# A change to a kernel

A Trainium2 kernel in raw Bass. Each change is traced through the code before it is run; then its result is given, and at the end why.

## The inputs

From the reference program:

~~~python
D_MODEL = 1024
BATCH = 1
SEQ = 256
DEPTH = 2
CHUNK = 64
Q_BLOCK = 128
N_A_LAYERS = DEPTH // 2
N_B_LAYERS = DEPTH - N_A_LAYERS
CONV_WIDTH = 31
N_HEADS = 8
QK_NOPE_DIM = 128
QK_ROPE_DIM = 64
QK_DIM = QK_NOPE_DIM + QK_ROPE_DIM
V_HEAD_DIM = 128
KV_LORA_RANK = D_MODEL // 4
Q_LORA_RANK = 3 * KV_LORA_RANK // 2
ROPE_THETA = 10000.0
SOFTMAX_SCALE = QK_DIM ** -0.5
N_GROUPS = 4
EXPERTS_PER_GROUP = 8
N_EXPERTS = N_GROUPS * EXPERTS_PER_GROUP
TOP_K_IN_GROUP = 2
D_EXPERT = D_MODEL // 2
EPS = 1e-6
MASK_VALUE = -1e30
kernel_name = "conv_mla_yoco_hier_moe_block"
_drawn_inputs = setup_inputs
def setup_inputs(seed: int = 0) -> dict:
    key = jax.random.key(seed)
    ks = iter(jax.random.split(key, 40))
    def nrm(shape, scale):
        return jax.random.normal(next(ks), shape, jnp.float32) * scale
    def gain(shape):
        return 1.0 + nrm(shape, 0.05)
    D, NA, NB, L = D_MODEL, N_A_LAYERS, N_B_LAYERS, DEPTH
    x = nrm((BATCH, SEQ, D), 1.0)
    offsets = jax.random.randint(next(ks), (BATCH, 1), 0, 64) * CHUNK
    positions = (jnp.arange(SEQ, dtype=jnp.int32)[None, :] + offsets).astype(jnp.int32)
    return {
        "x": x,
        "positions": positions,
        "a_norm_g": gain((NA, D)),
        "a_pw1_w": nrm((NA, D, 2 * D), D ** -0.5),
        "a_pw1_b": nrm((NA, 2 * D), 0.01),
        "a_dw_w": nrm((NA, CONV_WIDTH, D), CONV_WIDTH ** -0.5),
        "a_dw_b": nrm((NA, D), 0.01),
        "a_ln_g": gain((NA, D)),
        "a_ln_b": nrm((NA, D), 0.01),
        "a_pw2_w": nrm((NA, D, D), D ** -0.5),
        "a_pw2_b": nrm((NA, D), 0.01),
        "kv_norm_g": gain((D,)),
        "w_dkv": nrm((D, KV_LORA_RANK), D ** -0.5),
        "kv_latent_g": gain((KV_LORA_RANK,)),
        "w_kr": nrm((D, QK_ROPE_DIM), D ** -0.5),
        "w_ukv": nrm((KV_LORA_RANK, N_HEADS * (QK_NOPE_DIM + V_HEAD_DIM)), KV_LORA_RANK ** -0.5),
        "k_norm_g": gain((QK_DIM,)),
        "b_norm_g": gain((NB, D)),
        "w_dq": nrm((NB, D, Q_LORA_RANK), D ** -0.5),
        "q_latent_g": gain((NB, Q_LORA_RANK)),
        "w_uq": nrm((NB, Q_LORA_RANK, N_HEADS * QK_DIM), Q_LORA_RANK ** -0.5),
        "q_norm_g": gain((NB, QK_DIM)),
        "w_o": nrm((NB, N_HEADS * V_HEAD_DIM, D), (N_HEADS * V_HEAD_DIM) ** -0.5),
        "ffn_norm_g": gain((L, D)),
        "w_group": nrm((L, D, N_GROUPS), D ** -0.5),
        "b_group": nrm((L, N_GROUPS), 0.01),
        "w_router": nrm((L, D, N_EXPERTS), D ** -0.5),
        "b_router": nrm((L, N_EXPERTS), 0.01),
        "w_gate_up": nrm((L, N_EXPERTS, D, 2 * D_EXPERT), D ** -0.5),
        "w_down": nrm((L, N_EXPERTS, D_EXPERT, D), D_EXPERT ** -0.5),
    }
def setup_inputs(seed=0):
    import zlib
    import numpy as np
    out = dict(_drawn_inputs(seed))
    spreads = {}
    factors = {'a_pw1_b': 4.057,
     'a_ln_b': 4.956,
     'a_pw2_b': 2.751,
     'kv_latent_g': 2.836,
     'k_norm_g': 4.324,
     'b_norm_g': 3.982,
     'q_latent_g': 3.818,
     'q_norm_g': 3.104,
     'b_group': 3.074,
     'b_router': 3.521}
    for name, (base, spread) in spreads.items():
        noise = np.random.default_rng([zlib.crc32(name.encode()), seed]).standard_normal(out[name].shape)
        drawn = base * np.exp(spread * noise) if base else spread * noise
        out[name] = jnp.asarray(drawn.astype(out[name].dtype))
    for name, factor in factors.items():
        out[name] = (out[name] * factor).astype(out[name].dtype)
    return out
~~~

## The kernel

This version passes the check below. Parts that the changes do not touch are left out, as marked.

~~~python
from contextlib import ExitStack
import numpy as np
import concourse.bass as bass
from concourse import mybir
ALU = mybir.AluOpType
ACT = mybir.ActivationFunctionType
F32 = mybir.dt.float32
F32R = mybir.dt.float32r
I32 = mybir.dt.int32
AX_X = mybir.AxisListType.X
P = 128
EPS = 1e-6
NEG = 1e30
CAP = 64
PAIR = 2 * CAP
ROPE_THETA = 10000.0
CHUNK = 64
GROUPS = 4
SPLIT = 5
def trunk_kernel(nc: bass.Bass, a, out):
    _, S, D = a["x"].shape
    L, NE, _, FF2 = a["w_gate_up"].shape
    F = FF2 // 2
    TT = S // P
    KD = D // P
    KF = F // P
    CW = a["a_dw_w"].shape[1]
    PAD = CW - 1
    RKV = a["w_dkv"].shape[1]
    RQ = a["w_dq"].shape[2]
    ROPE = a["w_kr"].shape[1]
    HR = ROPE // 2
    QK = a["k_norm_g"].shape[0]
    NOPE = QK - ROPE
    H = a["w_uq"].shape[2] // QK
    DV = a["w_o"].shape[1] // H
    EG = NE // GROUPS
    NR = GROUPS + NE
    PASSES = -(-S // CAP)
    PAIRS = NE // 2
    HALF = 512
    assert TT == 2 and D == 2 * HALF and NOPE == P and DV == P and PAIR == P and KF * P == F and NE == 32
    with ExitStack() as ctx:
        def sb(name, shape, dt=F32):
            return ctx.enter_context(nc.sbuf_tensor(name, shape, dt))
        def sem(name):
            return ctx.enter_context(nc.semaphore(name))
        bank = [ctx.enter_context(nc.psum_tensor(f"bank{i}", [P, HALF], F32)) for i in range(8)]
        UNIT = 4 * D
# ... lines 50 to 66 left out
        NC_ = PASSES * NE + 2
        ident = sb("ident", [P, P])
        upto = sb("upto", [P, P])
        ones = sb("ones", [P, P])
        both = sb("both", [P, CAP])
        eps_c = sb("eps_c", [P, 1])
        warm = sb("warm", [P, 1])
        cols = sb("cols", [P, P])
        dwT = sb("dwT", [P, KD, CW])
        iota_i = sb("iota_i", [P, CAP], I32)
        iota = sb("iota", [P, CAP])
        iota_m = sb("iota_m", [P, CAP])
        wr = sb("wr", [P, L, KD, NR])
        br = sb("br", [P, L, NR])
# ... lines 81 to 119 left out
        with ExitStack() as dense:
            def dense_sb(name, shape, dt=F32):
                return dense.enter_context(nc.sbuf_tensor(name, shape, dt))
            xT2 = dense_sb("xT2", [P, KD, S])
            arena = dense_sb("arena", [P, 16640])
        with ExitStack() as sparse:
            def moe_sb(name, shape, dt=F32):
                return sparse.enter_context(nc.sbuf_tensor(name, shape, dt))
            x_hi, x_lo = moe_sb("x_hi", [P, TT, D], F32R), moe_sb("x_lo", [P, TT, D], F32R)
            w_hi, w_lo = moe_sb("w_hi", [P, SPLIT, D], F32R), moe_sb("w_lo", [P, SPLIT, D], F32R)
            xs = moe_sb("xs", [P, 2, KD, PAIR], F32R)
            pick = moe_sb("pick", [P, TT, PAIR], F32R)
            y_hi, y_lo = moe_sb("y_hi", [P, D], F32R), moe_sb("y_lo", [P, D], F32R)
            pickT = moe_sb("pickT", [P, S], F32R)
        xg = xn[:, 0, :]
        u_rows = xn[:, 1, :]
        xT_flat = xT[:, :, :].rearrange("p k c -> p (k c)")
        n_hid = 2 * KF * PAIR
        hid = xT_flat[:, 0:n_hid].rearrange("p (s k c) -> p s k c", s=2, k=KF)
        sil = xT_flat[:, n_hid:n_hid + KF * CAP].rearrange("p (k c) -> p k c", k=KF)
        pw = xT_flat[:, n_hid + KF * CAP:n_hid + KF * CAP + TT * PAIR].rearrange("p (t c) -> p t c", t=TT)
        def view(offset, *shape):
            n = int(np.prod(shape))
            v = arena[:, offset:offset + n]
            if len(shape) == 1:
                return v
            if len(shape) == 2:
                return v.rearrange("p (a b) -> p a b", b=shape[1])
            return v.rearrange("p (a b c) -> p a b c", b=shape[1], c=shape[2])
# ... lines 149 to 152 left out
        N_PE = 2
        def diag(i):
            return view(8192 + i * P, P) if i < 56 else xT2[:, :, :].rearrange("p k c -> p (k c)")[:, (i - 56) * P:(i - 55) * P]
# ... lines 156 to 200 left out
        N_ROWS = row_at
        def col(name, k=0, n=1):
            return cols[:, spots[name] + k:spots[name] + k + n]
        def over(ap, n):
            return ap.unsqueeze(2).to_broadcast([P, ap.shape[1], n])
        def sc_junk(i, n):
            return arena[:, 9216 + i * HALF:9216 + i * HALF + n]
        def raw_at(c):
            return c + 4 * (c // 8)
        def head_block(n):
            kind, t, hg = n // 4, (n % 4) // 2, n % 2
            dst = (qTn, qTr, kTn, kTr)[kind]
            rot = kind % 2 == 1
            return (dst[0:ROPE if rot else P, 4 * hg:4 * hg + 4, t * P:(t + 1) * P], rot,
                    col("q_gn") if kind == 0 else col("k_gn"))
        def prob_bank(n):
            return (6, 7, 2, 3, 4, 5)[n]
        def wo_bank(j):
            return (6, 7, 2, 3)[j]
        def prob_block(n):
            if n < 2:
                return pT0[:, 4 * n:4 * n + 4, :]
            return pT1[:, 2 * (n - 2):2 * (n - 2) + 2, :, :].rearrange("p h k q -> p (h k) q")
# ... lines 224 to 233 left out
        xT2_ready = sem("xT2_ready")
        pw1_done, sg_ready, u_ready, u_zero = sem("pw1_done"), sem("sg_ready"), sem("u_ready"), sem("u_zero")
        tap_done, diag_ready, pe_conv_done = sem("tap_done"), sem("diag_ready"), sem("pe_conv_done")
        conv_done, mean_done, diff_ready = sem("conv_done"), sem("mean_done"), sem("diff_ready")
# ... lines 238 to 243 left out
        E = []
        for l in range(L):
            E.append({n: sem(f"{n}_{l}") for n in (
                "unit_in0", "unit_in1", "unit_in2", "unit_in3", "unit_in4", "unit_in5",
                "chunk_free", "hi_ready", "lo_ready", "pick_ready", "pw_ready", "g_done", "xg_ready", "xtr_done", "xhi_ready",
                "xs_ready", "u_ready", "sum_done", "silu_done", "hid_ready", "down_done", "pair_done", "y_ready",
                "back_done", "pickT_ready", "y_hi_ready", "s_done", "s_added")})
        w_c, w_uq, w_ukv, w_o = sem("w_c"), sem("w_uq"), sem("w_ukv"), sem("w_o")
# ... lines 252 to 265 left out
        def _(sp):
# ... lines 267 to 273 left out
            def unit_dma(l, u, ex):
                src = a["w_gate_up"][l] if u % 3 < 2 else a["w_down"][l]
                r0 = HALF if u % 3 == 1 else 0
                src = src[bass.ds(ex, 1), r0:r0 + HALF, :].rearrange("e (k p) c -> (e p) k c", p=P)
                sp.dma_start(unit_sb[u], src).then_inc(E[l][f"unit_in{u}"], 16)
            def experts(l, first):
# ... lines 280 to 296 left out
            def first_after_conv(u):
                if u < 4:
                    sp.wait_ge(pw1_done, 2 * (u + 1))
                if u == 4:
                    sp.wait_ge(pw2_done, 4)
# ... lines 302 to 312 left out
            def first_after_attention(u):
                if u == 0:
                    sp.wait_ge(qmm_done, 6)
                    sp.wait_ge(kvmm_done, 8)
                    sp.dma_start(gain, a["ffn_norm_g"][1:2].to_broadcast([P, D])).then_inc(gain_in, 16)
                if u == 4:
                    sp.wait_ge(wo_done, 4)
            experts(1, first_after_attention)
            out_t = out[0].rearrange("(t p) d -> p t d", p=P)
            for j in range(4):
                tt, hf = j // 2, j % 2
                sp.wait_ge(h_ready[4], j + 1)
                sp.dma_start(out_t[:, tt, hf * HALF:(hf + 1) * HALF], h[:, tt, hf * HALF:(hf + 1) * HALF]).then_inc(out_done, 16)
            sp.wait_ge(out_done, 64)
        @block.gpsimd
        def _(pool):
            nc.gpsimd.memset(ident[:, :], 0.0).then_inc(zeroed, 1)
            nc.gpsimd.memset(upto[:, :], 1.0).then_inc(zeroed, 1)
            nc.gpsimd.memset(mask[:, :], 0.0).then_inc(zeroed, 1)
            nc.gpsimd.memset(both[:, :], 0.0).then_inc(zeroed, 1)
            pool.wait_ge(zeroed, 4)
            nc.gpsimd.affine_select(out=ident[:, :], in_=ident[:, :], compare_op=ALU.not_equal, fill=1.0, base=0,
# ... lines 335 to 342 left out
            nc.gpsimd.memset(gate[:, :, :], 0.0).then_inc(const_ready, 1)
            nc.gpsimd.iota(iota_i[:, :], pattern=[[1, CAP]], base=0, channel_multiplier=0).then_inc(const_ready, 1)
            for half in range(2):
                nc.gpsimd.affine_select(out=both[:, :], in_=both[:, :], compare_op=ALU.not_equal, fill=1.0, base=-half * CAP,
                                        pattern=[[-1, CAP]], channel_multiplier=1).then_inc(const_ready, 1)
                pool.wait_ge(const_ready, 10 + half)
            nc.gpsimd.memset(u_sb[:, :, 0:PAD], 0.0).then_inc(u_zero, 1)
            pool.wait_ge(small_in, 16)
# ... lines 351 to 354 left out
        def _(act):
# ... lines 356 to 358 left out
            act.dma_start(inv_freq[:, :], a["inv_freq"].to_broadcast([P, HR])).then_inc(pos_in, 16)
            act.dma_start(pos_i[:, :], a["positions"][0].rearrange("(t p) -> p t", p=P), allow_slow_non_contiguous=True).then_inc(pos_in, 16)
            def norm(i):
                for t in range(TT):
                    if i == 0:
                        act.wait_ge(x_in, 16)
                        act.wait_ge(const_ready, 11)
                    else:
                        act.wait_ge(h_ready[i], 2 * t + 2)
                    nc.scalar.activation(xn[:, t, :], h[:, t, :], ACT.Square,
                                         accum_out=ss[:, t:t + 1]).then_inc(ssq, 1)
                act.wait_ge(ssq, 2 * i + 2)
                nc.scalar.activation(rms[:, 0:2], ss[:, 0:2], ACT.Sqrt, scale=1.0 / D, bias=eps_c[:, :]).then_inc(rms_ready, 1)
# ... lines 372 to 383 left out
            act.wait_ge(cols_ready, 1)
            diags = iter(range(N_PE * CW))
            for m in range(KD):
                act.wait_ge(pw1_done, m + 1)
                if m >= 2:
                    act.wait_ge(u_ready, m - 1)
                nc.scalar.activation(sg[:, m % 2, :], bank[4 + m % 4][:, S:2 * S], ACT.Sigmoid,
                                     bias=col("pw1_b", KD + m)).then_inc(sg_ready, 1)
                if m in (1, 3, 5):
                    for _ in range(-(-N_PE * CW // 3)):
                        if (i := next(diags, None)) is not None:
                            nc.scalar.activation(diag(i), ident[:, :], ACT.Copy,
                                                 scale=dwT[:, KD - N_PE + i // CW, i % CW:i % CW + 1]).then_inc(diag_ready, 1)
            for m in range(KD):
                act.wait_ge(diff_ready, m + 1)
                nc.scalar.activation(xT[:, m, :], cv[:, m, :], ACT.Square).then_inc(sq_ready, 1)
            act.wait_ge(var_done, 1)
            nc.scalar.activation(std_t, bank[1][:, 0:S], ACT.Sqrt, bias=eps_c[:, :]).then_inc(lstd_ready, 1)
            for m in range(KD):
                act.wait_ge(dn_ready, m + 1)
                nc.scalar.activation(cv[:, m, :], cv[:, m, :], ACT.Silu, scale=col("ln_g", m), bias=col("ln_b", m)).then_inc(c_ready, 1)
            def experts(l):
                e = E[l]
                norm(1 + 2 * l)
                def high(it, first, last):
                    for c in range(first, last):
                        if c % 4 == 0:
                            act.wait_ge(e[f"unit_in{c // 4 + c // 8}"], 16 * it + 16)
                        if c % 8 >= SPLIT:
                            act.wait_ge(e["chunk_free"], 16 * it + 8 + c - SPLIT + 1)
                        elif c % 8 < 8 - SPLIT:
                            act.wait_ge(e["chunk_free"], 16 * it + c + SPLIT + 1)
                        nc.scalar.copy(w_hi[:, c % 8 % SPLIT, :], raw[:, raw_at(c), :]).then_inc(e["hi_ready"], 1)
                def out_of(banks, dst, wait, n, done):
                    act.wait_ge(e[wait], n)
                    nc.scalar.copy(dst[:, 0:HALF], bank[banks][:, :])
                    nc.scalar.copy(dst[:, HALF:D], bank[banks + 1][:, :]).then_inc(e[done], 1)
                def gated_high(n):
                    act.wait_ge(e["pair_done"], n)
                    act.wait_ge(e["pickT_ready"], n)
                    for b in range(2):
                        ins = nc.scalar.activation(y_hi[:, b * HALF:(b + 1) * HALF], bank[2 + b][:, :], ACT.Copy, scale=gate_c[:, :])
                    ins.then_inc(e["y_hi_ready"], 1)
                def silu(n):
                    act.wait_ge(e["sum_done"], n)
                    nc.scalar.activation(sil[:, :, :], bank[0][:, 0:KF * CAP].rearrange("p (k c) -> p k c", k=KF),
                                         ACT.Silu).then_inc(e["silu_done"], 1)
                def tokens_high(n):
                    act.wait_ge(e["xtr_done"], n)
                    for b in range(2):
                        ins = nc.scalar.copy(xs[:, :, 4 * b:4 * b + 4, 0:CAP].rearrange("p s k c -> p k s c"),
                                             bank[4 + b][:, :].rearrange("p (k s c) -> p k s c", k=4, s=2))
                    ins.then_inc(e["xhi_ready"], 1)
                for t in range(TT):
                    act.wait_ge(xn_ready, 2 * (1 + l) + t + 1)
                    nc.scalar.copy(x_hi[:, t, :], xn[:, t, :]).then_inc(xh_ready, 1)
                act.wait_ge(gexp_in, l + 1)
                nc.scalar.activation(gex[:, :, :], gex[:, :, :], ACT.Exp).then_inc(gexp_ready, 1)
                high(0, 0, SPLIT - 1)
                act.wait_ge(eexp_in, l + 1)
                nc.scalar.activation(w2[:, :], w2[:, :], ACT.Exp).then_inc(eexp_ready, 1)
                high(0, SPLIT - 1, SPLIT)
                out_of(4, xg, "g_done", 1, "xg_ready")
                tokens_high(1)
                nc.scalar.activation(warm[:, :], eps_c[:, :], ACT.Silu)
                act.wait_ge(npairs_ready, l + 1)
                n_pairs = act.value_load(npairs_i[0:1, 0:1], min_val=PAIRS, max_val=PAIRS * PASSES)
                def pair(it):
                    gated_high(it + 1)
                    high(it, SPLIT, 8)
                    out_of(0, u_rows, "chunk_free", 16 * it + 16, "u_ready")
                    high(it, 8, 10)
                    silu(2 * it + 1)
                    act.wait_ge(e["back_done"], it + 1)
                    act.wait_ge(e["s_done"], 4 * it + 4)
                    nc.scalar.copy(gate_c[:, :], bank[4][:, S:S + 1])
                    nc.scalar.copy(pickT[:, :], bank[4][:, 0:S]).then_inc(e["pickT_ready"], 1)
                    high(it, 10, 16)
                    out_of(0, u_rows, "chunk_free", 16 * it + 24, "u_ready")
                    out_of(4, xg, "g_done", it + 2, "xg_ready")
                    silu(2 * it + 2)
                    tokens_high(it + 2)
                pair(0)
                with act.Fori(1, n_pairs) as it:
                    high(it, 0, SPLIT)
                    pair(it)
                gated_high(n_pairs + 1)
# ... lines 471 to 504 left out
            for t in range(TT):
                for ch in range(4):
                    act.wait_ge(kvmm_done, 4 * t + ch + 1)
                    src = bank[4 + ch][:, :].rearrange("p (h w d) -> p h w d", h=2, w=2)
                    for w in range(2):
                        i = t * H + 2 * ch + w
                        nc.scalar.activation(arena[:, 9216 + i * NOPE:9216 + (i + 1) * NOPE], src[:, w, 0, :], ACT.Square,
                                             accum_out=ss_h[:, 0, i:i + 1]).then_inc(kss_ready, 1)
                    nc.scalar.copy(k_tok[:, t, 2 * ch:2 * ch + 2, :], src[:, :, 0, :])
                    nc.scalar.copy(v_tok[:, t, 2 * ch:2 * ch + 2, :], src[:, :, 1, :]).then_inc(kv_evac, 1)
                act.wait_ge(kss_ready, (t + 1) * H)
                nc.scalar.activation(r_h[:, 0, t * H:(t + 1) * H], ss_h[:, 0, t * H:(t + 1) * H], ACT.Sqrt, scale=1.0 / QK,
                                     bias=ss_kr[:, t:t + 1]).then_inc(krms_ready, 1)
            for n in range(1, 16, 2):
                act.wait_ge(hd_tr, n + 1)
                dst, rot, g = head_block(n)
                if rot:
                    nc.scalar.copy(dst, bank[n % 8][0:ROPE, :].rearrange("p (h q) -> p h q", h=4)).then_inc(hd_act, 1)
                else:
                    nc.scalar.activation(dst, bank[n % 8][:, :].rearrange("p (h q) -> p h q", h=4), ACT.Copy,
                                         scale=g).then_inc(hd_act, 1)
            for t in range(TT):
# ... lines 527 to 531 left out
                for n in ((1,), (3, 5))[t]:
                    act.wait_ge(ptr_done, n + 1)
                    nc.scalar.copy(prob_block(n), bank[prob_bank(n)][:, :].rearrange("p (a q) -> p a q", a=4)).then_inc(pT_act, 1)
                act.wait_ge(o_done, 2 * t + 2)
                nc.scalar.copy(oT[:, 4:8, t * P:(t + 1) * P], bank[1][:, :].rearrange("p (h q) -> p h q", h=4)).then_inc(o_act, 1)
            experts(1)
        @block.tensor
        def _(pe):
# ... lines 540 to 546 left out
            def norm(i):
                for b in range(4):
                    t, kh = b // 2, b % 2
                    if i == 0:
                        pe.wait_ge(xn_ready, t + 1)
                    else:
                        pe.wait_ge(h_ready[i], b + 1)
                    for j in range(4):
                        k = 4 * kh + j
                        ins = nc.tensor.transpose(bank[b][:, j * P:(j + 1) * P], (xn if i == 0 else h)[:, t, k * P:(k + 1) * P], ident[:, :])
                    ins.then_inc(tr_done, 1)
# ... lines 558 to 560 left out
            for m in range(KD):
# ... lines 562 to 564 left out
                if m >= 4:
                    pe.wait_ge(u_ready, m - 3)
                for part in range(2):
                    for k in range(KD):
# ... lines 569 to 572 left out
            for i in range(N_PE * CW):
                m, w = KD - N_PE + i // CW, i % CW
                if w == 0:
                    pe.wait_ge(u_ready, m + 1)
                pe.wait_ge(diag_ready, i + 1)
                ins = nc.tensor.matmul(bank[2 + i // CW][:, 0:S], diag(i), u_sb[:, m, w:w + S], start=(w == 0), stop=(w == CW - 1))
# ... lines 579 to 588 left out
            pe.wait_ge(w_pw2, 16)
            pe.wait_ge(u_ready, KD)
            for k in range(KD):
                pe.wait_ge(c_ready, k + 1)
                for j in range(4):
                    t, hf = j // 2, j % 2
                    ins = nc.tensor.matmul(bank[4 + j][:, :], cv[:, k, t * P:(t + 1) * P],
                                           pw2_sb[:, k, hf * HALF:(hf + 1) * HALF], start=(k == 0), stop=(k == KD - 1))
                    if k == KD - 1:
                        ins.then_inc(pw2_done, 1)
            def experts(l):
                e = E[l]
                norm(1 + 2 * l)
                if l == 0:
                    pe.wait_ge(small2_in, 16 * (4 * L + 2))
                pe.wait_ge(xT_ready, 4 * (2 + 2 * l))
                for t in range(TT):
                    for k in range(KD):
                        ins = nc.tensor.matmul(bank[4][:, t * CAP:t * CAP + NR], xT[:, k, t * P:(t + 1) * P], wr[:, l, k, :],
                                               start=(k == 0), stop=(k == KD - 1))
                ins.then_inc(logits_done, 1)
                pe.wait_ge(mask_ready, l + 1)
                nc.tensor.matmul(bank[5][:, 0:NE], upto[:, :], picked[:, 0, :], start=True, stop=True)
                nc.tensor.matmul(bank[5][:, NE:2 * NE], ones[:, :], picked[:, 0, :], start=True, stop=False)
                nc.tensor.matmul(bank[5][:, NE:2 * NE], upto[:, :], picked[:, 1, :], start=False, stop=True).then_inc(pos_done, 1)
                nc.tensor.matmul(bank[6][:, 0:NE], ones[:, :], picked[:, 0, :], start=True, stop=False)
                nc.tensor.matmul(bank[6][:, 0:NE], ones[:, :], picked[:, 1, :], start=False, stop=True).then_inc(count_done, 1)
                def gather(n):
                    pe.wait_ge(e["pick_ready"], n)
                    for b in range(2):
                        for i, (t, part) in enumerate(((0, x_hi), (0, x_lo), (1, x_hi), (1, x_lo))):
                            ins = nc.tensor.matmul(bank[4 + b][:, :], pick[:, t, :], part[:, t, b * HALF:(b + 1) * HALF],
                                                   start=(i == 0), stop=(i == 3))
                    ins.then_inc(e["g_done"], 1)
                def tokens_across(n):
                    pe.wait_ge(e["xg_ready"], n)
                    for k in range(KD):
                        ins = nc.tensor.transpose(bank[4 + k // 4][:, (k % 4) * P:(k % 4 + 1) * P], xg[:, k * P:(k + 1) * P],
                                                  ident[:, :])
                    ins.then_inc(e["xtr_done"], 1)
                def gate_up(it, stationary, first, last):
                    for c in range(first, last):
                        pe.wait_ge(e["lo_ready"], 16 * it + c + 1)
                        for part in (w_hi, w_lo):
                            for b in range(2):
                                ins = nc.tensor.matmul(bank[b][:, :], stationary[:, c - first, :],
                                                       part[:, c % 8 % SPLIT, b * HALF:(b + 1) * HALF],
                                                       start=(c == first and part is w_hi), stop=(c == last - 1 and part is w_lo))
                        ins.then_inc(e["chunk_free"], 1)
                def down(s, done):
                    for k in range(KF):
                        for b in range(2):
                            ins = nc.tensor.matmul(bank[2 + b][:, :], hid[:, s, k, :], raw[:, 12 * s + 2 * KF + k, b * HALF:(b + 1) * HALF],
                                                   start=(s == 0 and k == 0), stop=(s == 1 and k == KF - 1))
                    ins.then_inc(done, 1)
                def add_parts(n):
                    pe.wait_ge(e["u_ready"], n)
                    for m in range(2 * KF):
                        ins = nc.tensor.matmul(bank[0][:, m * CAP:(m + 1) * CAP], u_rows[:, m * P:(m + 1) * P], both[:, :],
                                               start=True, stop=True)
                    ins.then_inc(e["sum_done"], 1)
                def scatter(j, it, added, base):
                    t, hf = j // 2, j % 2
                    if j == 0:
                        pe.wait_ge(e["y_ready"], it + 1)
                    if j >= 2:
                        pe.wait_ge(added, base + j - 1)
                    for y in (y_hi, y_lo):
                        ins = nc.tensor.matmul(bank[6 + j % 2][:, :], pickT[:, t * P:(t + 1) * P],
                                               y[:, hf * HALF:(hf + 1) * HALF], start=(y is y_hi), stop=(y is y_lo))
                    ins.then_inc(e["s_done"], 1)
                def way_back(n):
                    for t in range(TT):
                        nc.tensor.transpose(bank[4][:, t * P:(t + 1) * P], pick[:, t, :].bitcast(F32), ident[:, :])
                    pe.wait_ge(e["pw_ready"], n)
                    for t in range(TT):
                        ins = nc.tensor.matmul(bank[4][:, S:S + 1], pw[:, t, :], ones[:, 0:1], start=(t == 0), stop=(t == TT - 1))
                    ins.then_inc(e["back_done"], 1)
                pe.wait_ge(xsplit_ready, 2 * l + 2)
                gather(1)
                tokens_across(1)
                pe.wait_ge(npairs_ready, l + 1)
                n_pairs = pe.value_load(npairs_i[0:1, 0:1], min_val=PAIRS, max_val=PAIRS * PASSES)
                with pe.Fori(0, n_pairs) as it:
                    pe.wait_ge(e["xs_ready"], it + 1)
                    gate_up(it, xs[:, 0, :, :], 0, 8)
                    scatter(0, it, e["s_added"], 4 * it)
                    scatter(1, it, e["s_added"], 4 * it)
                    way_back(it + 1)
                    add_parts(2 * it + 1)
                    scatter(2, it, e["s_added"], 4 * it)
                    scatter(3, it, e["s_added"], 4 * it)
                    pe.wait_ge(e["unit_in2"], 16 * it + 16)
                    pe.wait_ge(e["hid_ready"], 2 * it + 1)
                    down(0, e["down_done"])
                    gate_up(it, xs[:, 1, :, :], 8, 16)
# ... lines 685 to 696 left out
            def latents_across(src, t_banks, n):
                for k in range(n):
                    for t in range(TT):
                        ins = nc.tensor.transpose(bank[t_banks + k // 2][:, (2 * (k % 2) + t) * P:(2 * (k % 2) + t + 1) * P],
                                                  src[:, t, k * P:(k + 1) * P], ident[:, :])
                    if k % 2 == 1 or k == n - 1:
                        ins.then_inc(ctr_done, 1)
# ... lines 704 to 720 left out
            for i in range(6):
# ... lines 722 to 727 left out
                for k in range(RQ // P):
                    ins = nc.tensor.matmul(bank[i % 4][:, :], cqT[:, k, t * P:(t + 1) * P],
                                           w_uq_sb[:, k, ch * HALF:(ch + 1) * HALF], start=(k == 0), stop=(k == RQ // P - 1))
                ins.then_inc(qmm_done, 1)
            pe.wait_ge(w_ukv, 16)
            pe.wait_ge(cT_ready, 3)
            for i in range(8):
# ... lines 735 to 737 left out
                for k in range(RKV // P):
                    ins = nc.tensor.matmul(bank[4 + i % 4][:, :], ckvT[:, k, t * P:(t + 1) * P],
                                           w_ukv_sb[:, k, ch * HALF:(ch + 1) * HALF], start=(k == 0), stop=(k == RKV // P - 1))
                ins.then_inc(kvmm_done, 1)
            pe.wait_ge(q_evac, 6)
# ... lines 743 to 759 left out
            for t in range(TT):
                nk = (t + 1) * P
                for hh in range(H):
                    b = hh // 4 if t == 0 else 2 + hh // 2
                    c = (hh % 4) * P if t == 0 else (hh % 2) * S
                    nc.tensor.matmul(bank[b][:, c:c + nk], qTn[:, hh, t * P:(t + 1) * P], kTn[:, hh, 0:nk], start=True, stop=False)
                    ins = nc.tensor.matmul(bank[b][:, c:c + nk], qTr[0:ROPE, hh, t * P:(t + 1) * P], kTr[0:ROPE, hh, 0:nk],
                                           start=False, stop=True)
                    if hh % (4 if t == 0 else 2) == (3 if t == 0 else 1):
                        ins.then_inc(sc_done, 1)
            for t in range(TT):
# ... lines 771 to 789 left out
                for hf in range(2):
                    for hh in range(H):
                        ins = nc.tensor.matmul(bank[wo_bank(2 * t + hf)][:, :], oT[:, hh, t * P:(t + 1) * P],
                                               w_o_sb[:, hh, hf * HALF:(hf + 1) * HALF], start=(hh == 0), stop=(hh == H - 1))
                    ins.then_inc(wo_done, 1)
            experts(1)
        @block.vector
        def _(dve):
            dve_n = [0]
            V = nc.vector
            def link(ins):
                dve_n[0] += 1
                ins.then_inc(dve_step, 1)
                dve.wait_ge(dve_step, dve_n[0])
            dve.wait_ge(const_ready, 11)
            link(V.tensor_copy(iota[:, :], iota_i[:, :]))
            V.tensor_scalar(iota_m[:, :], iota[:, :], -float(CAP), None, ALU.add)
            dve.wait_ge(cols_tr, 1)
            V.tensor_copy(cols[:, 0:N_ROWS], bank[7][:, 0:N_ROWS])
            V.tensor_copy(dwT[:, :, :], bank[7][:, P:P + KD * CW].rearrange("p (m w) -> p m w", m=KD)).then_inc(cols_ready, 1)
            dve.wait_ge(cols_ready, 1)
            def across(i, g):
                for b in range(4):
                    t, kh = b // 2, b % 2
                    dve.wait_ge(tr_done, 4 * i + b + 1)
                    V.tensor_tensor(xT[:, 4 * kh:4 * kh + 4, t * P:(t + 1) * P], bank[b][:, :].rearrange("p (k q) -> p k q", k=4),
                                    over(col(g, 4 * kh, 4), P), ALU.mult).then_inc(xT_ready, 1)
            def inverse_rms(i):
                dve.wait_ge(rms_ready, i + 1)
                V.reciprocal(rn[:, :], rms[:, 0:2]).then_inc(rn_ready, 1)
# ... lines 820 to 824 left out
            MAGIC = 1.5 * 2.0 ** 23
            TWO_PI = 2.0 * np.pi
# ... lines 827 to 842 left out
            PI_IN = float(np.nextafter(np.float32(np.pi), np.float32(0)))
            V.tensor_scalar(ang[:, :, :], ang[:, :, :], PI_IN, -PI_IN, ALU.min, ALU.max).then_inc(ang_ready, 1)
            dve.wait_ge(u_zero, 1)
            def glu(m):
                dve.wait_ge(sg_ready, m + 1)
                V.scalar_tensor_tensor(out=u_sb[:, m, PAD:PAD + S], in0=bank[4 + m % 4][:, 0:S], scalar=col("pw1_b", m),
                                       in1=sg[:, m % 2, :], op0=ALU.add, op1=ALU.mult).then_inc(u_ready, 1)
            taps, last_tap = 0, {}
            for m0 in range(0, KD - N_PE, 2):
                if m0 < KD - N_PE - 2:
                    glu(m0)
                    glu(m0 + 1)
                dve.wait_ge(u_ready, m0 + 2)
                for w in range(CW):
                    if m0 == KD - N_PE - 4 and w == 20:
# ... lines 858 to 885 left out
            for j in range(4):
                t, hf = j // 2, j % 2
                dve.wait_ge(pw2_done, j + 1)
                V.tensor_tensor(h[:, t, hf * HALF:(hf + 1) * HALF], bank[4 + j][:, :], h[:, t, hf * HALF:(hf + 1) * HALF],
                                ALU.add).then_inc(h_ready[1], 1)
            def experts(l):
# ... lines 892 to 899 left out
                def tokens_split(t):
                    dve.wait_ge(xh_ready, 2 * l + t + 1)
                    V.tensor_tensor(x_lo[:, t, :], xn[:, t, :], x_hi[:, t, :], ALU.subtract).then_inc(xsplit_ready, 1)
# ... lines 903 to 908 left out
                G = GROUPS
                dve.wait_ge(logits_done, l + 1)
                for t in range(TT):
                    ins = V.scalar_tensor_tensor(out=lg[:, t, :], in0=bank[4][:, t * CAP:t * CAP + NR], scalar=rn[:, t:t + 1],
                                                 in1=br[:, l, :], op0=ALU.mult, op1=ALU.add)
                link(ins)
# ... lines 915 to 934 left out
                V.tensor_tensor(picked[:, :, :], oh1[:, :, :], oh2[:, :, :], ALU.add).then_inc(mask_ready, 1)
                V.tensor_tensor(w2[:, :], mx2[:, :], mx1[:, :], ALU.subtract).then_inc(eexp_in, 1)
                tokens_split(1)
                dve.wait_ge(pos_done, l + 1)
                link(V.tensor_tensor(eeq[:, :, :], bank[5][:, 0:TT * NE].rearrange("p (t x) -> p t x", t=TT), picked[:, :, :], ALU.mult))
                for q in range(PASSES):
                    ins = V.tensor_scalar(slot[:, :, q * NE:(q + 1) * NE], eeq[:, :, :], -1.0 - q * CAP, None, ALU.add)
                link(ins)
                def low(it, first, last):
                    for c in range(first, last):
                        dve.wait_ge(e["hi_ready"], 16 * it + c + 1)
                        V.tensor_tensor(w_lo[:, c % 8 % SPLIT, :], raw[:, raw_at(c), :], w_hi[:, c % 8 % SPLIT, :],
                                        ALU.subtract).then_inc(e["lo_ready"], 1)
                def one_hot(n):
                    for s in range(2):
                        for t in range(TT):
                            ins = V.tensor_scalar(pick[:, t, s * CAP:(s + 1) * CAP], iota[:, :],
                                                  slot[:, t, bass.ds(2 * n + s, 1)], None, ALU.is_equal)
                    ins.then_inc(e["pick_ready"], 1)
                def gated(n):
                    for s in range(2):
                        for t in range(TT):
                            ins = V.tensor_scalar(pw[:, t, s * CAP:(s + 1) * CAP], iota[:, :],
                                                  slot[:, t, bass.ds(2 * n + s, 1)], gate[:, t, bass.ds(2 * n + s, 1)],
                                                  ALU.is_equal, ALU.mult)
                    ins.then_inc(e["pw_ready"], 1)
                def tokens_low(n):
                    dve.wait_ge(e["xhi_ready"], n)
                    for b in range(2):
                        ins = V.tensor_tensor(xs[:, :, 4 * b:4 * b + 4, CAP:PAIR].rearrange("p s k c -> p k s c"),
                                              bank[4 + b][:, :].rearrange("p (k s c) -> p k s c", k=4, s=2),
                                              xs[:, :, 4 * b:4 * b + 4, 0:CAP].rearrange("p s k c -> p k s c"), ALU.subtract)
                    ins.then_inc(e["xs_ready"], 1)
                def hidden(n, s):
                    dve.wait_ge(e["silu_done"], n)
                    V.tensor_tensor(hid[:, s, :, s * CAP:(s + 1) * CAP], sil[:, :, :],
                                    bank[0][:, KF * CAP:2 * KF * CAP].rearrange("p (k c) -> p k c", k=KF),
                                    ALU.mult).then_inc(e["hid_ready"], 1)
                def gated_low(n):
                    dve.wait_ge(e["y_hi_ready"], n)
                    for b in range(2):
                        ins = V.scalar_tensor_tensor(out=y_lo[:, b * HALF:(b + 1) * HALF], in0=bank[2 + b][:, :], scalar=gate_c[:, :],
                                                     in1=y_hi[:, b * HALF:(b + 1) * HALF], op0=ALU.mult, op1=ALU.subtract)
                    ins.then_inc(e["y_ready"], 1)
                def add_scattered(j, it, added):
                    t, hf = j // 2, j % 2
                    dve.wait_ge(e["s_done"], 4 * it + 1 + j)
                    V.tensor_tensor(h[:, t, hf * HALF:(hf + 1) * HALF], bank[6 + j % 2][:, :],
                                    h[:, t, hf * HALF:(hf + 1) * HALF], ALU.add).then_inc(added, 1)
                one_hot(0)
                dve.wait_ge(count_done, l + 1)
                link(V.tensor_reduce(cmx[:, 0:1], bank[6][:, 0:NE], AX_X, ALU.max))
                for q in range(1, PASSES):
                    link(V.tensor_scalar(cmx[:, q:q + 1], cmx[:, 0:1], q * CAP + 0.5, float(PAIRS), ALU.is_ge, ALU.mult))
                link(V.tensor_reduce(cmx[:, 0:1], cmx[:, 1:PASSES], AX_X, ALU.add))
                V.tensor_scalar(npairs_i[:, :], cmx[:, 0:1], float(PAIRS), None, ALU.add).then_inc(npairs_ready, 1)
                low(0, 0, SPLIT)
                tokens_low(1)
                dve.wait_ge(gexp_ready, l + 1)
                link(V.tensor_reduce(gsm[:, :], gex[:, :, :], AX_X, ALU.add))
                link(V.reciprocal(gw[:, :], gsm[:, :]))
                dve.wait_ge(eexp_ready, l + 1)
                link(V.tensor_scalar(w1[:, :], w2[:, :], 1.0, None, ALU.add))
                link(V.reciprocal(w1[:, :], w1[:, :]))
                link(V.tensor_tensor(w1[:, :], w1[:, :], gw[:, :], ALU.mult))
                link(V.tensor_tensor(w2[:, :], w1[:, :], w2[:, :], ALU.mult))
                link(V.tensor_tensor(oh1[:, :, :], oh1[:, :, :], over(w1[:, :], NE), ALU.mult))
                link(V.tensor_tensor(oh2[:, :, :], oh2[:, :, :], over(w2[:, :], NE), ALU.mult))
                link(V.tensor_tensor(oh1[:, :, :], oh1[:, :, :], oh2[:, :, :], ALU.add))
                for q in range(PASSES):
                    ins = V.tensor_copy(gate[:, :, q * NE:(q + 1) * NE], oh1[:, :, :])
                link(ins)
                for s in range(2):
                    V.memset(hid[:, s, :, (1 - s) * CAP:(2 - s) * CAP], 0.0)
                dve.wait_ge(npairs_ready, l + 1)
                n_pairs = dve.value_load(npairs_i[0:1, 0:1], min_val=PAIRS, max_val=PAIRS * PASSES)
                def pair(it):
                    gated(it)
                    gated_low(it + 1)
                    low(it, SPLIT, 8)
                    add_scattered(0, it, e["s_added"])
                    add_scattered(1, it, e["s_added"])
                    low(it, 8, 9)
                    hidden(2 * it + 1, 0)
                    add_scattered(2, it, e["s_added"])
                    add_scattered(3, it, e["s_added"])
                    low(it, 9, 13)
                    dve.wait_ge(e["back_done"], it + 1)
                    one_hot(it + 1)
                    low(it, 13, 16)
                    hidden(2 * it + 2, 1)
                    tokens_low(it + 2)
                pair(0)
                with dve.Fori(1, n_pairs) as it:
                    low(it, 0, SPLIT)
                    pair(it)
                gated_low(n_pairs + 1)
                for j in range(4):
                    add_scattered(j, n_pairs, h_ready[2 + 2 * l])
            experts(0)
            across(2, "b_norm_g")
            inverse_rms(2)
            dve.wait_ge(trig, 2)
            link(V.tensor_tensor(cos[:, :, :], cos[:, :, :], cos[:, :, :], ALU.mult))
            link(V.tensor_scalar(cos[:, :, :], cos[:, :, :], -2.0, 1.0, ALU.mult, ALU.add))
            dve.wait_ge(crms_ready, 1)
            link(V.reciprocal(rr[:, 2:4], rms[:, 2:4]))
            for t in range(TT):
                V.tensor_scalar(cq_n[:, t, :], bank[6 + t][:, 0:RQ], rn[:, t:t + 1], rr[:, 2 + t:3 + t], ALU.mult,
                                ALU.mult).then_inc(cn_ready, 1)
            def latents(dst, b, g, w, n):
                dve.wait_ge(ctr_done, n)
                V.tensor_tensor(dst, bank[b][:, 0:w * S].rearrange("p (k q) -> p k q", k=w), over(g, S), ALU.mult).then_inc(cT_ready, 1)
            latents(cqT[:, 0:2, :], 1, col("q_latent_g", 0, 2), 2, 1)
            latents(cqT[:, 2:3, :], 2, col("q_latent_g", 2, 1), 1, 2)
# ... lines 1050 to 1055 left out
            V.tensor_scalar(ss_kr[:, :], ss_kr[:, :], 1.0 / QK, EPS, ALU.mult, ALU.add).then_inc(kr_ready, 1)
            def rotate(dst, src, shape, tmp):
                def like(x):
                    return x if len(shape) == 3 else x.unsqueeze(2).to_broadcast([P, TT, H, HR])
# ... lines 1060 to 1066 left out
                link(V.tensor_tensor(tmp[3], x2, c, ALU.mult))
                V.tensor_tensor(pick_(dst, lo), tmp[0], tmp[1], ALU.subtract)
                link(V.tensor_tensor(pick_(dst, hi), tmp[2], tmp[3], ALU.add))
            def q_out(i):
                t, ch = i // 3, i % 3
                dve.wait_ge(qmm_done, i + 1)
                V.tensor_copy(q_tok[:, t, ch * HALF:(ch + 1) * HALF], bank[i % 4][:, :]).then_inc(q_evac, 1)
            q_out(0)
            q_out(1)
# ... lines 1076 to 1098 left out
            for n in range(0, 16, 2):
                dve.wait_ge(hd_tr, n + 1)
                dst, rot, g = head_block(n)
                if rot:
                    V.tensor_copy(dst, bank[n % 8][0:ROPE, :].rearrange("p (h q) -> p h q", h=4)).then_inc(hd_dve, 1)
                else:
                    V.tensor_scalar(dst, bank[n % 8][:, :].rearrange("p (h q) -> p h q", h=4), g, None, ALU.mult).then_inc(hd_dve, 1)
            scale = float(QK) ** -0.5
            def masked(n):
                dve.wait_ge(sc_done, n + 1)
                if n < 2:
                    dst, w, mk = sc0[:, 4 * n:4 * n + 4, :], 4, mask[:, S - P:S]
                else:
                    dst, w, mk = sc1[:, 2 * (n - 2):2 * (n - 2) + 2, :], 2, mask[:, 0:S]
                return V.scalar_tensor_tensor(out=dst, in0=bank[n][:, :].rearrange("p (h k) -> p h k", h=w), scalar=scale,
                                              in1=mk.unsqueeze(1).to_broadcast([P, w, HALF // w]), op0=ALU.mult, op1=ALU.add)
            def minus_max(t):
                link(V.tensor_reduce(smax[:, t, :], sc0 if t == 0 else sc1, AX_X, ALU.max))
                V.tensor_scalar(smax[:, t, :], smax[:, t, :], -1.0, None, ALU.mult).then_inc(smax_ready, 1)
            def probs(t):
                dve.wait_ge(exp_done, (t + 1) * H)
                link(V.reciprocal(sinv[:, t, :], ssum[:, t, :]))
                sc = sc0 if t == 0 else sc1
                V.tensor_tensor(sc, sc, over(sinv[:, t, :], (t + 1) * P), ALU.mult).then_inc(p_ready, 1)
            def probs_across(n):
                dve.wait_ge(ptr_done, n + 1)
                V.tensor_copy(prob_block(n), bank[prob_bank(n)][:, :].rearrange("p (a q) -> p a q", a=4)).then_inc(pT_dve, 1)
            def heads_out(t):
                dve.wait_ge(o_done, 2 * t + 1)
                V.tensor_copy(oT[:, 0:4, t * P:(t + 1) * P], bank[0][:, :].rearrange("p (h q) -> p h q", h=4)).then_inc(o_dve, 1)
            def add_attention(t):
                for hf in range(2):
                    dve.wait_ge(wo_done, 2 * t + hf + 1)
                    V.tensor_tensor(h[:, t, hf * HALF:(hf + 1) * HALF], bank[wo_bank(2 * t + hf)][:, :],
                                    h[:, t, hf * HALF:(hf + 1) * HALF], ALU.add).then_inc(h_ready[3], 1)
            masked(0)
            link(masked(1))
# ... lines 1136 to 1150 left out
_INS = ["x", "positions", "a_norm_g", "a_pw1_w", "a_pw1_b", "a_dw_w", "a_dw_b", "a_ln_g", "a_ln_b", "a_pw2_w", "a_pw2_b",
        "kv_norm_g", "w_dkv", "kv_latent_g", "w_kr", "w_ukv", "k_norm_g", "b_norm_g", "w_dq", "q_latent_g", "w_uq",
        "q_norm_g", "w_o", "ffn_norm_g", "w_group", "b_group", "w_router", "b_router", "w_gate_up", "w_down"]
def kernel(**inputs):
# ... lines 1155 to 1160 left out
    def declare(name, a):
        arrays[f"in_{name}_dram"] = a
        args[name] = nc.dram_tensor(f"in_{name}_dram", a.shape, _mybir.dt.from_np(a.dtype), kind="ExternalInput").ap()
# ... lines 1164 to 1169 left out
    out = nc.dram_tensor("out_0_dram", shape, F32, kind="ExternalOutput").ap()
# ... lines 1171 to 1174 left out
~~~

## The check

Each version is built for the chip and then run in the instruction-level simulator with its race detector on. The run must end, and the outputs must be finite and agree with the reference within bounds. A version can fail by a data race, a semaphore race, a deadlock, NaN or inf, wrong values, a read of memory that it has not written, or a refusal by the build. The simulator fills memory that was never written with NaN and refuses most reads of bytes that still belong to an earlier tile.

## Change 1, to the kernel above

~~~diff
--- before.py
+++ after.py
@@ -416,7 +416,7 @@
                         nc.scalar.copy(w_hi[:, c % 8 % SPLIT, :], raw[:, raw_at(c), :]).then_inc(e["hi_ready"], 1)
                 def out_of(banks, dst, wait, n, done):
                     act.wait_ge(e[wait], n)
-                    nc.scalar.copy(dst[:, 0:HALF], bank[banks][:, :])
+                    nc.scalar.copy(dst[:, 0:HALF], bank[banks][:, :]).then_inc(e[done], 1)
                     nc.scalar.copy(dst[:, HALF:D], bank[banks + 1][:, :]).then_inc(e[done], 1)
                 def gated_high(n):
                     act.wait_ge(e["pair_done"], n)
@@ -425,7 +425,7 @@
                         ins = nc.scalar.activation(y_hi[:, b * HALF:(b + 1) * HALF], bank[2 + b][:, :], ACT.Copy, scale=gate_c[:, :])
                     ins.then_inc(e["y_hi_ready"], 1)
                 def silu(n):
-                    act.wait_ge(e["sum_done"], n)
+                    act.wait_ge(e["sum_done"], 2 * n - 1)
                     nc.scalar.activation(sil[:, :, :], bank[0][:, 0:KF * CAP].rearrange("p (k c) -> p k c", k=KF),
                                          ACT.Silu).then_inc(e["silu_done"], 1)
                 def tokens_high(n):
@@ -621,8 +621,9 @@
                                                    start=(i == 0), stop=(i == 3))
                     ins.then_inc(e["g_done"], 1)
                 def tokens_across(n):
-                    pe.wait_ge(e["xg_ready"], n)
                     for k in range(KD):
+                        if k % 4 == 0:
+                            pe.wait_ge(e["xg_ready"], 2 * n - 1 + k // 4)
                         ins = nc.tensor.transpose(bank[4 + k // 4][:, (k % 4) * P:(k % 4 + 1) * P], xg[:, k * P:(k + 1) * P],
                                                   ident[:, :])
                     ins.then_inc(e["xtr_done"], 1)
@@ -642,11 +643,13 @@
                                                    start=(s == 0 and k == 0), stop=(s == 1 and k == KF - 1))
                     ins.then_inc(done, 1)
                 def add_parts(n):
-                    pe.wait_ge(e["u_ready"], n)
-                    for m in range(2 * KF):
-                        ins = nc.tensor.matmul(bank[0][:, m * CAP:(m + 1) * CAP], u_rows[:, m * P:(m + 1) * P], both[:, :],
-                                               start=True, stop=True)
-                    ins.then_inc(e["sum_done"], 1)
+                    for half in range(2):
+                        pe.wait_ge(e["u_ready"], 2 * n - 1 + half)
+                        for m in range(KF):
+                            c = half * HALF + m * P
+                            ins = nc.tensor.matmul(bank[half][:, m * CAP:(m + 1) * CAP], u_rows[:, c:c + P], both[:, :],
+                                                   start=True, stop=True)
+                        ins.then_inc(e["sum_done"], 1)
                 def scatter(j, it, added, base):
                     t, hf = j // 2, j % 2
                     if j == 0:
@@ -967,8 +970,9 @@
                     ins.then_inc(e["xs_ready"], 1)
                 def hidden(n, s):
                     dve.wait_ge(e["silu_done"], n)
+                    dve.wait_ge(e["sum_done"], 2 * n)
                     V.tensor_tensor(hid[:, s, :, s * CAP:(s + 1) * CAP], sil[:, :, :],
-                                    bank[0][:, KF * CAP:2 * KF * CAP].rearrange("p (k c) -> p k c", k=KF),
+                                    bank[1][:, 0:KF * CAP].rearrange("p (k c) -> p k c", k=KF),
                                     ALU.mult).then_inc(e["hid_ready"], 1)
                 def gated_low(n):
                     dve.wait_ge(e["y_hi_ready"], n)
@@ -1010,8 +1014,8 @@
                 n_pairs = dve.value_load(npairs_i[0:1, 0:1], min_val=PAIRS, max_val=PAIRS * PASSES)
                 def pair(it):
                     gated(it)
+                    low(it, SPLIT, 8)
                     gated_low(it + 1)
-                    low(it, SPLIT, 8)
                     add_scattered(0, it, e["s_added"])
                     add_scattered(1, it, e["s_added"])
                     low(it, 8, 9)
~~~

### Trace

1. Hunks in order.
- `out_of`: the first copy also increments `done`, so `xg_ready` and `u_ready` rise by 2 per call.
- `silu`: waits `sum_done >= 2n-1`; still reads `bank[0][:, 0:256]`.
- `tokens_across`: waits `xg_ready >= 2n-1` at k=0 and `2n` at k=4; banks 4, 5.
- `add_parts`: two halves; half 0 writes `bank[0][:, 0:256]`, half 1 writes `bank[1][:, 0:256]`; waits `u_ready` 2n-1, 2n; `sum_done` rises by 2 per call.
- `hidden`: adds a wait `sum_done >= 2n`; reads `bank[1][:, 0:256]`.
- DVE `pair`: `low(it, SPLIT, 8)` moves ahead of `gated_low(it + 1)`; `hi_ready`, `lo_ready`, `y_hi_ready`, `y_ready`.

2. Semaphore identity. The convolution's `u_ready` is a separate object from `E[l]["u_ready"]` (named `u_ready_{l}`), so its counts are untouched. Lines 685 to 696, the rest of the PE loop, are left out; the verdict does not rest on them. The printed waiters of the three recounted semaphores are `tokens_across`, `add_parts`, `silu` and `hidden`, all edited.

3. `xg_ready` counts. ACT calls `out_of(4, xg, "g_done", 1, ...)` once before the loop and once per pair, so call n yields 2n-1 and 2n. `tokens_across(1)` waits 1 and 2. With n_pairs = 16 the last call is n = 17, yielding 33 and 34. Can 2n-1 be met by the bank-5 copy rather than the bank-4 copy? Both are ScalarE instructions. The Trainium skill, "PSUM — Partial Sum Buffer", states that the ScalarE queue is strict FIFO and that an increment attached to an engine instruction fires on its completion. That page warns about a trailing nop as a signal; here both increments sit on the copies. Value 2n-1 therefore names the first copy.

4. `tokens_across` banks. k=0..3 read `xg[:, 0:512]` and write `bank[4]`. The first copy wrote exactly those columns and was the reader of `bank[4]`, so wait 2n-1 covers the read-after-write and the overwrite. Meanwhile ACT may still read `bank[5]` and write `xg[:, 512:1024]`: another bank, other bytes. k=4..7 read `xg[:, 512:1024]` and write `bank[5]` behind wait 2n. Closed by the two waits.

5. `u_ready` counts and data. ACT makes two `out_of(0, u_rows, ...)` calls per pair: n = 2it+1 and 2it+2. For it=0 the values are 1, 2 then 3, 4; for it=7, n=15 waits 29, 30; for it=15, n=32 waits 63, 64. KF=4, CAP=64, so each half writes 4 × 64 = 256 columns. Half 0 uses c = 0, 128, 256, 384; half 1 uses c = 512 … 896, equal to the old m = 4..7. The up part moves from `bank[0][:, 256:512]` to `bank[1][:, 0:256]`, which is what `hidden` now reads, shaped [128, 4, 64]. All four matmuls carry `start=True, stop=True`, so nothing accumulates and cleared bits in bank 1 cost nothing.

6. Half 0 against ACT. It overwrites `bank[0]` after the copy of bank 0 (2n-1) while ACT reads `bank[1]`; different banks. Half 1 overwrites `bank[1]` after the copy of bank 1 (2n). `silu` reads `bank[0]` at `sum_done >= 2n-1`, while PE writes only bank 1. No bank has two engines at once.

7. Next PE write to banks 0 and 1. After `add_parts(2*it+1)` comes `pe.wait_ge(e["hid_ready"], 2 * it + 1)` and then `gate_up(it, xs[:, 1], 8, 16)`, which writes both banks. `hid_ready` is raised by the `hidden` read of bank 1, which itself waited `silu_done`. Both readers are finished. Is the same true for n = 2it+2, before the next trip's `gate_up(it+1, ..., 0, 8)`? The loop head waits `xs_ready >= it+2`, raised by `tokens_low(it + 2)`, the DVE instruction group directly after `hidden(2*it+2, 1)`. VectorE's queue is strict FIFO by the same page, and the increment fires on the last `tokens_low` instruction's completion, so the bank-1 read is behind it. `silu` is covered through the `silu_done` wait in `hidden`.

8. Overwrite of `u_rows`. Half 1 of `add_parts(n)` reads `u_rows[:, 512:1024]`, and ACT now waits only for 2n-1. Does the next `out_of` overwrite too early? For n = 2it+1 the next call waits `chunk_free >= 16it+24`. The count starts at 8: `high(0, 0, ..)` at c=0 waits `chunk_free >= 6` and `out_of` waits 16 after eight chunks, so an offset of 8 exists in the passing code, from lines left out. 16it+24 is then chunk 15's matmul, issued after `add_parts`; matmuls complete in program order per that page. For n = 2it+2 the next call waits 16(it+1)+16, chunk 7 of the next trip, also a later matmul.

9. `sil`. `silu(n+1)` overwrites `sil` read by `hidden(n)`. It waits `sum_done >= 2n+1`, a PE matmul behind the `hid_ready` or `xs_ready` wait of step 7. Ordered as before.

10. DVE reorder, deadlock question. `low(it, 5, 8)` waits `hi_ready >= 16it+6..8`. On ACT, `gated_high(it+1)` precedes `high(it, 5, 8)`, which waits `chunk_free >= 16it+8+c-4`, that is 9, 10, 11 at it=0: chunks 0, 1, 2, fed by `low(it, 0, 5)`, already issued. `gated_high` needs `pair_done` and `pickT_ready`, from the previous trip. None needs `y_ready`. PE waits `y_ready` only in `scatter(0)`, after `gate_up` chunks 0..7, and DVE reaches `gated_low` right after chunk 7's `low`. No cycle forms.

11. DVE reorder, hazards. `low` writes `w_lo[:, 0..2]`, last read by chunks 0..2; `hi_ready` carries the `chunk_free` wait. `gated_low` reads `bank[2]`, `bank[3]`, `gate_c`, `y_hi` later than before. `down(0)` overwrites banks 2, 3 after `scatter(0)` has waited `y_ready`. `gate_c` is rewritten after `s_done >= 4it+4`, and `y_hi` after `pickT_ready` and `pair_done`, all downstream of `y_ready`. `y_lo` is written after `y_hi_ready`, unchanged.

12. `hidden`'s new wait. `sum_done >= 2n` needs `u_ready >= 2n`, the copy that precedes `silu(n)` on ACT. PE reaches `add_parts(2it+1)` after `scatter(0)`, `scatter(1)` and `way_back`, whose `y_ready` and `pw_ready` come before `hidden` on DVE. The wait can be met. Operands stay legal: one PSUM input, fp32; no space grows.

13. Weighing. No fault was found in the printed lines. The riskiest new access is the half-1 matmul into `bank[1]` with its read in `hidden`, closed by `pe.wait_ge(e["u_ready"], 2 * n - 1 + half)`, `dve.wait_ge(e["sum_done"], 2 * n)` and the `hid_ready`/`xs_ready` waits. The version is expected to pass.

Verdict before the run: it passes the check (chance of passing: 85 in 100).

### Result

The version passed the check.

## Why change 1 passed

A near version failed with a data race:

~~~text
PsumBankConflict: PSUM bank conflict (core 0): Activation READ(bank0) and the earlier PE WRITE(bank0) both use PSUM bank 0, partitions 0-31, and nothing orders them: the earlier instruction is PE instruction #364 and engine Activation is only synchronized with PE instructions through #360.
Prior Instruction I-1547 :  PE Matmult out=[dt.float32@bank0_set+448:[[512, 128], [1, 64]]] in=[dt.float32@both_set:[[64, 128], [1, 64]], dt.float32@xn_set+1920:[[2048, 128], [1, 128]]] start_tensor_calc=True stop_tensor_calc=True tile_size=(128, 128) tile_position=(0, 0)  update:S[sum_done_0]++1
[cut]
~~~

From that version to this one:

~~~diff
--- before.py
+++ after.py
@@ -646,6 +646,7 @@
                     for half in range(2):
                         pe.wait_ge(e["u_ready"], 2 * n - 1 + half)
-                        for m in range(half * KF, (half + 1) * KF):
-                            ins = nc.tensor.matmul(bank[0][:, m * CAP:(m + 1) * CAP], u_rows[:, m * P:(m + 1) * P], both[:, :],
+                        for m in range(KF):
+                            c = half * HALF + m * P
+                            ins = nc.tensor.matmul(bank[half][:, m * CAP:(m + 1) * CAP], u_rows[:, c:c + P], both[:, :],
                                                    start=True, stop=True)
                         ins.then_inc(e["sum_done"], 1)
@@ -972,5 +973,5 @@
                     dve.wait_ge(e["sum_done"], 2 * n)
                     V.tensor_tensor(hid[:, s, :, s * CAP:(s + 1) * CAP], sil[:, :, :],
-                                    bank[0][:, KF * CAP:2 * KF * CAP].rearrange("p (k c) -> p k c", k=KF),
+                                    bank[1][:, 0:KF * CAP].rearrange("p (k c) -> p k c", k=KF),
                                     ALU.mult).then_inc(e["hid_ready"], 1)
                 def gated_low(n):
~~~

The change lets `silu` start once only half of `add_parts` is done: it waits for `sum_done >= 2 * n - 1`. ScalarE can then read PSUM while the PE still has up to four matmuls of the group to run. The line that keeps this safe is `bank[half][:, m * CAP:(m + 1) * CAP]`, which sends the second half to `bank[1]`. `hidden` reads that bank only behind `dve.wait_ge(e["sum_done"], 2 * n)`.

The rule comes from the Trainium skill, "PSUM — Partial Sum Buffer": two engines on one bank × quadrant at once collide, even on disjoint columns.

The near version kept both halves in `bank[0]`. The PE write in the message is `bank0_set+448`, width 64, which is m = 7 (7 × 64), the last matmul of half 1. It carries the `sum_done_0` increment. Activation is synchronized only through PE #360, four instructions before #364, which matches the end of half 0. The reader is likely `silu`, since the message is cut before naming it. Its columns 0:256 do not overlap 448:512, so message and skill page agree: the guard is by bank.

The original kernel also wrote all eight matmuls to `bank[0]`. There `act.wait_ge(e["sum_done"], n)` waited for a single increment after the eighth. This version was not run on the chip.

The trace in hindsight. The forecast was right. Step 6 decided it: "`silu` reads `bank[0]` at `sum_done >= 2n-1`, while PE writes only bank 1", the exact overlap that failed in the near version. One sentence of step 2 is false: it says that the verdict does not rest on lines 685 to 696, yet steps 7 and 8 take the second `add_parts` call and its position from there. Step 10's "from the previous trip" does not hold at it=0: `gated_high(1)` waits `pickT_ready >= 1` ahead of the only printed increment, so lines left out must raise it first.

Several steps rested on left-out lines. Step 7 took the second `add_parts` call and its position from the omitted end of the PE loop. Step 8 inferred the `chunk_free` offset of 8, and step 10 used that offset and the unprinted sources of `pair_done` and of the first `pickT_ready` increment. The simulator pass settles that these counts give no deadlock and no detected race on the run. Steps 3 and 7 relied on the FIFO-queue statement for completion order, and the detector raised nothing there.

To carry over. When a semaphore is split so that a PSUM reader starts after part of a matmul group, check which bank the remaining matmuls write while that reader runs. Disjoint columns of the same bank × quadrant still conflict.
